# A change to a kernel

A Trainium2 kernel in Tile. Each change is traced through the code before it is run; then its result is given, and at the end why.

## The inputs

From the reference program:

~~~python
D_MODEL = 1024
BATCH = 1
SEQ = 1024
DEPTH = 1
N_META = 16
HGRN_HEAD_V = 128
HGRN_WIDTH = D_MODEL // 2
HGRN_HEADS = HGRN_WIDTH // HGRN_HEAD_V
HGRN_EXPAND = 128
HGRN_KDIM = HGRN_HEADS * HGRN_EXPAND
CHUNK = 64
POOL_WINDOWS = (2, 4, 8, 16)
POOL_GROUPS = len(POOL_WINDOWS)
POOL_WIDTH = D_MODEL // 2
POOL_GROUP_DIM = POOL_WIDTH // POOL_GROUPS
D_FF = 2816
CONV_WIDTH = 3
EPS = 1e-6
LOG_FLOOR = 1e-30
SPLITS = (HGRN_KDIM, HGRN_KDIM, HGRN_WIDTH, HGRN_WIDTH, POOL_WIDTH, D_MODEL, D_MODEL)
IN_COLS = sum(SPLITS)
kernel_name = "hybrid_hgrn2_pool_convffn_trunk"
_drawn_inputs = setup_inputs
def setup_inputs(seed: int = 0) -> dict:
    key = jax.random.key(seed)
    ks = jax.random.split(key, 24)
    nrm = lambda k, shape, s: jax.random.normal(k, shape, jnp.float32) * s
    gain = lambda k, shape: 1.0 + nrm(k, shape, 0.05)
    return {
        "x": nrm(ks[0], (BATCH, SEQ, D_MODEL), 1.0),
        "meta_tokens": nrm(ks[1], (N_META, D_MODEL), 1.0),
        "mix_norm_pre": gain(ks[2], (DEPTH, D_MODEL)),
        "mix_norm_post": gain(ks[3], (DEPTH, D_MODEL)),
        "w_in": nrm(ks[4], (DEPTH, D_MODEL, IN_COLS), D_MODEL ** -0.5),
        "hgrn_lower_bounds": nrm(ks[5], (DEPTH, HGRN_KDIM), 0.5),
        "hgrn_out_norm": gain(ks[6], (DEPTH, HGRN_WIDTH)),
        "w_branch_hgrn": nrm(ks[7], (DEPTH, HGRN_WIDTH, D_MODEL), HGRN_WIDTH ** -0.5),
        "pool_proj": nrm(ks[8], (DEPTH, POOL_GROUPS, POOL_GROUP_DIM, POOL_GROUP_DIM), POOL_GROUP_DIM ** -0.5),
        "pool_scale": gain(ks[9], (DEPTH, POOL_WIDTH)),
        "w_branch_pool": nrm(ks[10], (DEPTH, POOL_WIDTH, D_MODEL), POOL_WIDTH ** -0.5),
        "w_out": nrm(ks[11], (DEPTH, D_MODEL, D_MODEL), D_MODEL ** -0.5),
        "ffn_norm_pre": gain(ks[12], (DEPTH, D_MODEL)),
        "ffn_norm_post": gain(ks[13], (DEPTH, D_MODEL)),
        "ffn_w_gate": nrm(ks[14], (DEPTH, D_MODEL, D_FF), D_MODEL ** -0.5),
        "ffn_w_up": nrm(ks[15], (DEPTH, D_MODEL, D_FF), D_MODEL ** -0.5),
        "ffn_conv_w": nrm(ks[16], (DEPTH, CONV_WIDTH, D_FF), CONV_WIDTH ** -0.5),
        "ffn_conv_b": nrm(ks[17], (DEPTH, D_FF), 0.02),
        "ffn_w_down": nrm(ks[18], (DEPTH, D_FF, D_MODEL), D_FF ** -0.5),
    }
def setup_inputs(seed=0):
    import zlib
    import numpy as np
    out = dict(_drawn_inputs(seed))
    spreads = {}
    factors = {'ffn_conv_b': 4.908}
    for name, (base, spread) in spreads.items():
        noise = np.random.default_rng([zlib.crc32(name.encode()), seed]).standard_normal(out[name].shape)
        drawn = base * np.exp(spread * noise) if base else spread * noise
        out[name] = __import__('jax').numpy.asarray(drawn.astype(out[name].dtype))
    for name, factor in factors.items():
        out[name] = (out[name] * factor).astype(out[name].dtype)
    return out
~~~

## The kernel

This version passes the check below. Parts that the changes do not touch are left out, as marked.

~~~python
from contextlib import ExitStack
import concourse.bass as bass
import concourse.tile as tile
from concourse import mybir
from concourse.masks import make_identity
from concourse._compat import with_exitstack
F32 = mybir.dt.float32
F32R = mybir.dt.float32r
U8 = mybir.dt.uint8
AF = mybir.ActivationFunctionType
ALU = mybir.AluOpType
P = 128
D = 1024
SEQ = 1024
NM = 16
L = SEQ + NM
KD = D // P
HALO = 2
T0 = NM - HALO
TQ = L - T0
CW = TQ // 3
TILES = ((0, 1), (2, 3, 4), (5, 6, 7))
KS = (range(8), range(7, -1, -1), range(8))
LAST = 2
LATE_ON_POOL = tuple(HALO + i * P for i in (4, 5, 6))
SEAM = (("W", "W", "W", "W", "W", "W", "0.take", "1.take 0.add W 0.square m.join 0.norm 1.add 1.square 1.norm"),
        ("", "0.feat | W 1.load", "W 1.feat m.joined m.take", "W m.add m.square", "W m.norm", "W", "m.feat 2.take 2.add", "2.square 3.take 2.norm 3.add", "W 3.square 4.take 3.norm 4.add 4.square 4.norm"),
        ("2.load", "W 2.feat", "W", "3.feat W quarters", "4.feat W 4.sums 4.t2 4.neg", "W 4.t1 4.b22",
         "5.take 4.d3 5.add 4.t3", "5.square 6.take 5.norm 6.add 4.t4", ""))
SEAM4 = ("6.square 5.feat 7.take 6.norm 7.add", "7.square 5.sums 7.norm", "6.feat 5.t2 5.neg 6.sums", "", "7.feat 6.t2 6.neg 7.sums", "7.t2 5.t1 6.t1", "", "7.neg 7.t1 5.b22", "6.b22 5.d3 6.d3 7.b22", "5.t3 7.d3 6.t3 7.t3 5.t4 6.t4 7.t4")
HEADS = 4
NCH = 8
FF = 2816
KF = FF // P
POOL_WINDOWS = (2, 4, 8, 16)
EPS = 1e-6
LOG_FLOOR = 1e-30
KT = 6
HT = 514
HN = HT - HALO
HP = 528
HO = 16 - HALO
EARLY = 4
EARLY_G = 2
SUMS_AT = {5: (2,), 6: (2, 1), 8: (3,), 9: (1, 3), 10: (1, 4), 11: (4, 0), 12: (0, 0)}
FM_SLOTS = 26
LP = 1088
U0 = LP - L
# ... lines 49 to 59 stand in the diff
@with_exitstack
def trunk_kernel(ctx: ExitStack, tc: tile.TileContext, x, meta_tokens, mix_norm_pre,
                 mix_norm_post, w_in, hgrn_lower_bounds, hgrn_out_norm, w_branch_hgrn,
                 pool_proj, pool_scale, w_branch_pool, w_out, ffn_norm_pre, ffn_norm_post,
                 ffn_w_gate, ffn_w_up, ffn_conv_w, ffn_conv_b, ffn_w_down, out):
    nc = tc.nc
    act, dve, pool_e, pe = nc.scalar, nc.vector, nc.gpsimd, nc.tensor
    cnt = [0]
    const = ctx.enter_context(tc.tile_pool(name="const", bufs=1))
    upool = ctx.enter_context(tc.tile_pool(name="upool", bufs=2))
    wst = ctx.enter_context(tc.tile_pool(name="wst", bufs=3))
    PSUM = bass.MemoryType.PSUM
    stage = {}
    def open_pool(key, bufs, space=bass.MemoryType.SB):
        stage[key] = ExitStack()
        cnt[0] += 1
        stage[key, "p"] = stage[key].enter_context(
            tc.tile_pool(name=f"{key}{cnt[0]}", bufs=bufs, space=space, reuse_waits="tile"))
    def close_pool(*keys):
        for key in keys:
            stage[key].close()
    dram = ctx.enter_context(tc.tile_pool(name="dram", bufs=1, space=bass.MemoryType.DRAM))
    def nm(s):
        cnt[0] += 1
        return f"{s}_{cnt[0]}"
    def slot(n, dtype=F32, name="s"):
        return stage["fm", "p"].tile([P, n], dtype, tag="fm", name=nm(name), padded_shape=[P, LP])
    def ubig(dtype, name, n=KD * LP):
        return upool.tile([P, n], dtype, tag="u", name=nm(name), padded_shape=[P, KD * LP])
    def bank(name="ps"):
        return stage["ps", "p"].tile([P, 512], F32, tag="ps", name=nm(name))
    def pair(name):
        return stage["pf", "p"].tile([P, 1024], F32, tag="pf", name=nm(name))
    def pair_banks(name="pt"):
        t = pair(name)
        return t[:, :512], t[:, 512:]
    def wraw_tile():
        return wst.tile([P, 1024], F32, tag="wraw", name=nm("wraw"), bufs=NRAW)
    def small(shape, name, tag, bufs=4):
        return sm.tile(shape, F32, tag=tag, name=nm(name), bufs=bufs)
    def rr(a):
        return a.bitcast(F32)
    open_pool("fm", FM_SLOTS)
    stage["sm"] = ExitStack()
    sm = stage["sm"].enter_context(tc.tile_pool(name="sm", bufs=4))
    open_pool("ps", 8, PSUM)
    eps_t = const.tile([P, 1], F32, name="eps_t")
    dve.memset(eps_t, EPS)
    act.activation(small([P, 1], "std", "ns"), eps_t, AF.Sqrt)
    ident = const.tile([P, P], F32, name="ident")
    make_identity(nc, ident)
    onesm = slot(P, name="onesm")
    pool_e.memset(onesm, 1.0 / P)
    onesr = const.tile([P, P], F32R, name="onesr")
    pool_e.tensor_copy(onesr, onesm)
    def gain_bc(src, name):
        t = slot(D, name=name)
        nc.sync.dma_start(t, src[0].partition_broadcast(P))
        return t
    def wsplit(src, n_k, n_c, eng=dve):
        raw = wst.tile([P, n_k * n_c], F32, tag="wraw", name=nm("wraw"), bufs=NRAW, padded_shape=[P, 1024])
        stage["load"] = nc.sync.dma_start(raw.rearrange("p (k c) -> p k c", k=n_k), src)
        hi = wst.tile([P, n_k * n_c], F32R, tag="whi", name=nm("whi"), padded_shape=[P, 1024])
        lo = wst.tile([P, n_k * n_c], F32R, tag="wlo", name=nm("wlo"), padded_shape=[P, 1024])
        act.copy(hi, raw)
        eng.tensor_tensor(lo, raw, rr(hi), ALU.subtract)
        return [(hi.rearrange("p (k c) -> p k c", k=n_k), lo.rearrange("p (k c) -> p k c", k=n_k))]
    def wsplit2(*srcs):
        raw, (hi, lo) = wraw_tile(), (wst.tile([P, 1024], F32R, tag=t, name=nm(t)) for t in ("whi", "wlo"))
        views = [[t[:, i * 512 : (i + 1) * 512].rearrange("p (k c) -> p k c", k=4) for t in (raw, hi, lo)] for i in range(2)]
        for (r, _, _), src in zip(views, srcs):
            stage["load"] = nc.sync.dma_start(r, src)
        act.copy(hi, raw)
        dve.tensor_tensor(lo, raw, rr(hi), ALU.subtract)
        return [(h, l) for _, h, l in views]
    class Loader:
        def __init__(self, srcs, get=wsplit):
            self.srcs, self.get, self.got, self.at = srcs, get, [], 0
            self.ahead()
        def ahead(self):
# ... lines 140 to 148 left out
        pe.matmul(ps, ahi, bhi, start=first, stop=False)
        pe.matmul(ps, ahi, blo, start=False, stop=False)
        pe.matmul(ps, alo, bhi, start=False, stop=last)
# ... lines 152 to 158 left out
        whi, wlo = ws
# ... lines 160 to 170 left out
        for (lo, n), ps in zip(chunks, banks):
# ... lines 172 to 174 left out
    class Strassen:
        ORDER = ("P1", "P2", "P6", "P5", "P3", "P7", "P4")
        MOVING = dict(P1="b11", P2="b21", P3="b22", P4="t4", P5="t1", P6="t2", P7="t3")
        SECOND = ("P3", "P5", "P7")
        def __init__(self, units, run, early, quarters, base, halo, put, whole):
# ... lines 180 to 185 left out
            for u in run:
                self.seq += [(u, p) for p in self.ORDER if u >= early or p not in ("P1", "P2")]
            self.got, self.at, self.kept, self.begun = [], 0, [], {}
        def ahead(self, n):
            while len(self.got) < min(len(self.seq), self.at + n):
                i = len(self.got)
                if i % 2 == 0 and i // 2 < len(self.kept):
                    parts_, tags = self.kept[i // 2]
                    both = [wst.tile([P, 1024], F32R, tag=t, name=nm(t), bufs=NRAW) for t in tags]
                    for t, src in zip(both, parts_):
                        self.loaded = nc.sync.dma_start(rr(t), src)
# ... lines 197 to 200 left out
                    self.hi = wst.tile([P, 1024], F32R, tag="whi", name=nm("whi"))
# ... lines 202 to 205 left out
                act.copy(hi, src)
                (pool_e if 4 <= i < 2 * self.early else dve).tensor_tensor(lo, src, rr(hi), ALU.subtract)
# ... lines 208 to 214 left out
        def load_unit(self, u):
# ... lines 216 to 219 left out
            for h in range(2):
                t = wraw_tile()
                v = t.rearrange("p (k c) -> p k c", k=4)
                self.loaded = nc.sync.dma_start(v, wblock(w, 4 * h, 4, c, 2 * P))
# ... lines 224 to 229 left out
            pool_e.tensor_tensor(s1, a21, a22, ALU.add)
            pool_e.tensor_tensor(s2, s1, a11, ALU.subtract)
            pool_e.tensor_tensor(s3, a11, a21, ALU.subtract)
            pool_e.tensor_tensor(s4, a12, s2, ALU.subtract)
# ... lines 234 to 273 left out
        def first(self, u):
# ... lines 275 to 277 left out
            return (lambda: act.copy(self.p1s[u], self.product(u, "P1")),
# ... lines 279 to 284 left out
        def rest(self, u, between=None, load=None):
# ... lines 286 to 289 left out
            dve.tensor_tensor(u2, u2, self.product(u, "P6"), ALU.add)
# ... lines 291 to 298 left out
            dve.tensor_tensor(own, own, self.product(u, "P7"), ALU.add)
# ... lines 300 to 302 left out
            if load is not None:
                self.load_unit(load)
            self.put(u, 1, 0, u2, x4)
            self.whole(u, 1)
        def finish(self, at=0):
# ... lines 308 to 321 left out
    def put(q, src, d, eng, bq=None):
        for (ks, hi), (_, lo) in zip(parts(q + "h", d, bq or fq), parts(q + "l", d, bq or fq)):
            act.copy(hi, src[:, ks])
            eng.tensor_tensor(lo, src[:, ks], rr(hi), ALU.subtract)
    def row_rstd(ssq, rows, tag):
        std = small([P, 1], "std", tag + "s")
        act.activation(std[:rows], ssq[:rows], AF.Sqrt, bias=eps_t[:rows], scale=1.0 / D)
        rstd = small([P, 1], "rstd", tag + "r")
        dve.reciprocal(rstd[:rows], std[:rows])
        return rstd
    def norm_steps(row, rows, gbc):
        ssq = small([P, 1], "ssq", "nq")
# ... lines 334 to 343 left out
    def feature_steps(un, rows, uhi, ulo, t_at, more=None):
        for j in range(2):
# ... lines 346 to 351 left out
            act.copy(h, src)
# ... lines 353 to 362 left out
    WIN = w_in[0]
    CQ, CF, CI, CG, CV, CA, CB = 0, 512, 1024, 1536, 2048, 2560, 3584
# ... lines 365 to 384 left out
    for at, n, src in ((0, 3 * KF, ffn_conv_w[0].rearrange("j (f p) -> (j f) p", p=P)),
                       (3 * KF, KF, ffn_conv_b[0].rearrange("(f p) -> f p", p=P)),
                       (4 * KF, HEADS, hgrn_lower_bounds[0].rearrange("(h p) -> h p", p=P)),
                       (4 * KF + HEADS, HEADS, hgrn_out_norm[0].rearrange("(h p) -> h p", p=P)),
                       (4 * KF + 2 * HEADS, HEADS, pool_scale[0].rearrange("(h p) -> h p", p=P))):
# ... lines 390 to 396 left out
    def params():
# ... lines 398 to 408 left out
        dve.tensor_scalar(oml, lb, -1.0, 1.0, ALU.mult, ALU.add)
# ... lines 410 to 414 left out
    def split_wi(raw):
        if len(wi) < 3:
            hi, lo = (wst.tile([P, 1024], F32R, tag=t, name=nm(t)) for t in ("whi", "wlo"))
        else:
            hi, lo = slot(1024, F32R, "wihi"), slot(1024, F32R, "wilo")
        act.copy(hi, raw)
# ... lines 421 to 431 left out
    def v_out(ps, t0):
        if t0 == 0:
            act.copy(vm_hl[: 2 * NM], ps[: 2 * NM, :])
            nc.sync.dma_start(vm_low[:NM], vm_hl[NM : 2 * NM])
        else:
            v = slot(512, name="v")
            act.copy(v, ps)
# ... lines 439 to 454 left out
    def v_feat(i):
        if i < len(vtiles):
            t0, rows = vtiles[i]
            to_features(uns[i], rows, uhi, ulo, t0, sums_of(t0) if t0 >= NM + 5 * P else None)
            if t0 == 0:
                act.copy(um[:, :, :NM], rr(uhi[:, :, :NM]))
                dve.tensor_copy(um[:, :, NM:], rr(ulo[:, :, :NM]))
    vd = dram.tile([NCH, P, 512], F32, name="vscr")
    vmd = dram.tile([NM, 512], F32, name="vmscr")
    um = slot(2 * NM * KD, F32R, "um").rearrange("p (k c) -> p k c", k=KD)
    vm_ = slot(D, name="vm")
    vm_hl, vm_low = vm_[:, :512], vm_[:, 512:]
    LEVELS = (2, 4, 8, 16, 32, 64)
    SB = 32
    masks = {}
    mbase = const.tile([P, SB], U8, name="mbase")
    mtmps = slot(P + len(LEVELS) * P // 2, name="mtmps")
    mtmp = mtmps[:, :P]
    pool_e.memset(mtmp, 1.0)
    pool_e.affine_select(out=mtmp, in_=mtmp, compare_op=ALU.is_ge, fill=0.0, base=0,
                         pattern=[[-2, P // 2], [0, 2]], channel_multiplier=1)
    pool_e.affine_select(out=mtmp, in_=mtmp, compare_op=ALU.is_ge, fill=0.0, base=0,
                         pattern=[[2, P // 2], [1, 2]], channel_multiplier=-1)
    for w in (P // 2, SB):
        pool_e.tensor_tensor(mtmp[:, :w], mtmp[:, :w], mtmp[:, w : 2 * w], ALU.add)
    pool_e.tensor_copy(mbase, mtmp[:, :SB])
    for i, h in enumerate(l for l in LEVELS if l < SB):
        mt = mtmps[:, P + i * P // 2 : P + (i + 1) * P // 2]
        pool_e.memset(mt, 1.0)
        pool_e.affine_select(out=mt, in_=mt, compare_op=ALU.is_ge, fill=0.0, base=0,
                             pattern=[[-2 * h, P // (2 * h)], [0, h]], channel_multiplier=1)
        pool_e.affine_select(out=mt, in_=mt, compare_op=ALU.is_ge, fill=0.0, base=h - 1,
                             pattern=[[2 * h, P // (2 * h)], [0, h]], channel_multiplier=-1)
        for w in (SB, SB // 2):
            pool_e.tensor_tensor(mt[:, :w], mt[:, :w], mt[:, w : 2 * w], ALU.add)
        masks[h] = const.tile([P, SB // 2], U8, name=f"mask{h}")
        pool_e.tensor_copy(masks[h], mt[:, : SB // 2])
    HF = NM + HN
    M0 = 2 * NM
    def V(c, h):
        return heads[h]["v"][:, c * P : (c + 1) * P]
    def u_all(k, lo, n):
        return uhi[:, k, lo : lo + n], ulo[:, k, lo : lo + n]
    def u_q(k, lo, n):
        return uhi[:, k, T0 + lo : T0 + lo + n], ulo[:, k, T0 + lo : T0 + lo + n]
    def blocks(t, lo, h):
        return t[:, lo : NM + L].rearrange("p (b two h) -> p b two h", two=2, h=h)
    heads = [dict() for _ in range(HEADS)]
    def eng(op):
        return pool_e if op in POOLED else dve
    sgs = {}
    fdr, kdr = (dram.tile([HEADS, P, NM + L], F32, name=n) for n in ("fscr", "kscr"))
    kbdr = dram.tile([HEADS, P, SEQ], F32, name="kbscr")
    qdr = dram.tile([HEADS, P, TQ], F32, name="qscr")
    sgd = dram.tile([EARLY_G, P, TQ], F32, name="gscr")
    sgs = {}
    def post_g(h, pg):
        sg = slot(TQ, name="sg")
        for (lo, n), ps in zip(CH_Q, pg):
            act.activation(sg[:, lo : lo + n], ps[:, :n], AF.Sigmoid)
        if h < EARLY_G:
            nc.sync.dma_start(sgd[h], sg)
        else:
            sgs[h] = sg
    def put_f(m, half, g):
        n = HN if half else HF
        both = slot(2 * HP, name="fk")
        f, k = both[:, :n], both[:, HP : HP + n]
        act.activation(f, g, AF.Sigmoid)
        act.activation(k, g, AF.Sigmoid, scale=-1.0)
        dve.tensor_scalar(f, f, oml[:, m : m + 1], lb[:, m : m + 1], ALU.mult, ALU.add)
        dve.tensor_scalar(f, f, LOG_FLOOR, None, ALU.max)
        act.activation(k, k, AF.Copy, scale=oml[:, m : m + 1])
        t0 = NM + (HF if half else 0)
        for t, d in ((f, fdr), (k, kdr)):
            nc.sync.dma_start(d[m][:, t0 : t0 + n], t)
            if not half:
                nc.sync.dma_start(d[m][:, :NM], t[:, :NM])
        f2, k2 = (t[:, n - HN :].rearrange("p (b two) -> p b two", two=2) for t in (f, k))
        kb = g[:, n - HN :]
        b2 = kb.rearrange("p (b two) -> p b two", two=2)
        act.copy(b2[:, :, 0], k2[:, :, 0])
        dve.reciprocal(b2[:, :, 1], f2[:, :, 1])
        dve.tensor_tensor(b2[:, :, 1], b2[:, :, 1], k2[:, :, 1], ALU.mult)
        nc.sync.dma_start(kbdr[m][:, half * HN : half * HN + HN], kb)
# ... lines 540 to 546 stand in the diff
            nc.sync.dma_start(k, kdr[h])
            nc.sync.dma_start(vmeta, vmd[:, h * P : (h + 1) * P])
        yield
        pool_e.memset(f[:, NM - 1 : NM], 1.0)
        pool_e.memset(k[:, NM - 1 : NM], 0.0)
        sc, near = slot(NCH * P, name="sc"), small([P, NCH * SB], "near", "near", 2)
        n3 = near.rearrange("p (c t) -> p c t", c=NCH)
        scm = small([NM, HALO], "scm", "scm", 2)
        pool_e.memset(near, 0.0)
        pool_e.memset(sc, 0.0)
        def grow(lv):
            lo = 0 if lv < NM else M0
            kc, fc, qc, fq_ = blocks(k, lo, lv), blocks(f, lo, lv), blocks(q, M0, lv), blocks(f, M0, lv)
            n, nq = (NM + L - lo) // (2 * lv), SEQ // (2 * lv)
            eng(f"uk{lv}.{h}").tensor_tensor(kc[:, :, 0, :], kc[:, :, 0, :], fc[:, :, 1, :1].to_broadcast([P, n, lv]),
                                             ALU.mult)
            if lv == 1:
                q2 = q[:, M0:].rearrange("p (b two) -> p b two", two=2)
                dve.tensor_tensor(q2, q2, fq_[:, :, 0, :].to_broadcast([P, nq, 2]), ALU.mult)
            else:
                eng(f"uq{lv}.{h}").tensor_tensor(qc[:, :, 1, :], qc[:, :, 1, :],
                                                 fq_[:, :, 0, :1].to_broadcast([P, nq, lv]), ALU.mult)
            dve.tensor_tensor(fc[:, :, 0, :1], fc[:, :, 0, :1], fc[:, :, 1, :1], ALU.mult)
        def level_mm(lv):
            ps = bank("sl")
            for c in range(NCH):
                t = M0 + c * P
                if lv >= SB:
                    for i in range(P // (2 * lv)):
                        s, n = t + 2 * lv * i, 2 * lv * i
                        pe.matmul(ps[n : n + lv, c * lv : (c + 1) * lv], k[:, s : s + lv], q[:, s + lv : s + 2 * lv],
                                  start=True, stop=True)
                    continue
                for n in range(0, P, SB):
                    own = slice(t + n, t + n + SB)
                    rhs = q[:, own].rearrange("p (b two h) -> p b two h", two=2, h=lv)[:, :, 1, :]
                    pe.matmul(ps[n : n + SB, c * SB // 2 : (c + 1) * SB // 2], k[:, own], rhs, start=True, stop=True)
            return ps
        def level_out(lv, ps):
            if lv >= SB:
                o3 = sc.rearrange("p (c t) -> p c t", c=NCH)
# ... lines 588 to 594 stand in the diff
            nb = SB // (2 * lv)
            m4 = masks[lv].rearrange("p (o b h) -> p o b h", o=1, h=lv).to_broadcast([P, NCH, nb, lv])
            dve.copy_predicated(o4, m4, p4)
        q2, f2 = (t[:, M0:].rearrange("p (b two) -> p b two", two=2) for t in (q, f))
        dve.tensor_tensor(q2[:, :, 1], q2[:, :, 1], f2[:, :, 1], ALU.mult)
        ps = bank("sb")
        for c in range(NCH):
            for n in range(0, P, SB):
                own = slice(M0 + c * P + n, M0 + c * P + n + SB)
                pe.matmul(ps[n : n + SB, c * SB : (c + 1) * SB], kb[:, own], q[:, own], start=True, stop=True)
        grow(1)
        dve.copy_predicated(n3, mbase.rearrange("p (o t) -> p o t", o=1).to_broadcast([P, NCH, SB]),
                            ps[:, : NCH * SB].rearrange("p (c t) -> p c t", c=NCH))
        yield
        for lv in LEVELS:
            if lv == NM:
                pm = bank("sm")
                for i in range(HALO):
                    pe.matmul(pm[:NM, i : i + 1], k[:, i * NM : (i + 1) * NM], q[:, NM + T0 + i : NM + T0 + i + 1],
                              start=True, stop=True)
                act.copy(scm, pm[:NM, :HALO])
            ps = level_mm(lv)
            grow(lv)
            level_out(lv, ps)
            if lv == SB // 2:
                for n in range(0, P, SB):
                    act.copy(sc.rearrange("p (c t) -> p c t", c=NCH)[n : n + SB, :, n : n + SB], n3[n : n + SB])
            yield
        heads[h]["v"] = slot(NCH * P, name="vh")
        with tc.issue_after(stage["load"].ins):
            nc.sync.dma_start(heads[h]["v"].rearrange("p (c v) -> p c v", c=NCH),
                              vd[:, :, h * P : (h + 1) * P].rearrange("c p v -> p c v"))
        kt = slot(NCH * P, name="kt")
        for j in range(2):
            pt = bank("pt")
            for i in range(4):
                t = M0 + (4 * j + i) * P
                pe.transpose(pt[:, i * P : (i + 1) * P], k[:, t : t + P], ident)
            act.copy(kt[:, j * 512 : (j + 1) * 512], pt)
        pm = bank("pt")
        pe.transpose(pm[:NM, :P], k[:, NM:M0], ident)
        ktm = small([NM, P], "ktm", "ktm", 2)
        act.copy(ktm, pm[:NM, :P])
        yield
        st = slot(NCH * P, name="st")
        ps = bank("ds")
        pe.matmul(ps[:, :P], ktm, vmeta, start=True, stop=True)
        act.copy(st[:, :P], ps[:, :P])
        for j in range(2):
            ps = bank("ds")
            cs = [c for c in range(4 * j, 4 * j + 4) if c < NCH - 1]
            for c in cs:
                i = c - 4 * j
                pe.matmul(ps[:, i * P : (i + 1) * P], kt[:, c * P : (c + 1) * P], V(c, h), start=True, stop=True)
            for c in cs:
                i, t = c - 4 * j, M0 + c * P
                dve.scalar_tensor_tensor(st[:, (c + 1) * P : (c + 2) * P], st[:, c * P : (c + 1) * P],
                                         f[:, t : t + 1], ps[:, i * P : (i + 1) * P], ALU.mult, ALU.add)
        yield
        o, rs = slot(TQ, name="o"), slot(TQ, name="rs")
        if h < EARLY_G:
            sgs[h] = slot(TQ, name="sg")
            with tc.issue_after(stage["load"].ins):
                nc.sync.dma_start(sgs[h], sgd[h])
        pm = bank("po")
        pe.matmul(pm[:, :HALO], vmeta, scm, start=True, stop=True)
        act.copy(o[:, :HALO], pm[:, :HALO])
        for j in range(2):
            ps = bank("po")
            for i in range(4):
                c = 4 * j + i
                t = M0 + c * P
                pe.matmul(ps[:, i * P : (i + 1) * P], V(c, h), sc[:, c * P : (c + 1) * P], start=True, stop=False)
                pe.matmul(ps[:, i * P : (i + 1) * P], st[:, c * P : (c + 1) * P], q[:, t : t + P],
                          start=False, stop=True)
            act.copy(o[:, HALO + j * 512 : HALO + (j + 1) * 512], ps)
        act.activation(rs, o, AF.Square)
        rh, rl = split(rs, "r", eng(f"rsl.{h}"))
        yield
        for lo, n in CH_Q:
            ps = bank("ms")
            pe.matmul(ps[:, :n], onesr, rh[:, lo : lo + n], start=True, stop=False)
            pe.matmul(ps[:, :n], onesr, rl[:, lo : lo + n], start=False, stop=True)
            act.activation(rs[:, lo : lo + n], ps[:, :n], AF.Ln, bias=eps_t)
        act.activation(rs, rs, AF.Exp, scale=-0.5)
        dve.scalar_tensor_tensor(o, o, ong[:, h : h + 1], rs, ALU.mult, ALU.mult)
        eng(f"osg.{h}").tensor_tensor(o, o, sgs[h], ALU.mult)
        heads[h] = dict(o=o)
    pooled, pin = {}, {}
    phi, plo = [None] * HEADS, [None] * HEADS
    def post_pv(g, pv):
        w = POOL_WINDOWS[g]
        vp, s1 = slot(L, name="vp"), slot(L, name="s1")
        s2 = slot(L, name="s2") if w > 2 else None
        for (lo, n), ps in zip(CH_ALL, pv):
            act.copy(vp[:, lo : lo + n], ps[:, :n])
        cur, step = vp, 1
        bufs = [s1, s2]
        while step < w:
# ... lines 694 to 700 stand in the diff
        w = POOL_WINDOWS[g]
        cur, vp = pooled[g]
        if w > T0 + 1:
            c1 = small([P, 1], "c1", "c1", 2)
            dve.tensor_reduce(c1, vp[:, 0 : T0 + 1], mybir.AxisListType.X, ALU.add)
            dve.tensor_scalar(cur[:, T0 : T0 + 1], c1, float(w) / (T0 + 1), None, ALU.mult)
        dve.scalar_tensor_tensor(cur[:, T0:L], cur[:, T0:L], 1.0 / w, vp[:, T0:L], ALU.mult, ALU.subtract)
        pin[g] = split(cur[:, T0:L], "pl")
    def split(src, name, eng=dve):
        hi, lo_ = slot(TQ, F32R, name + "h"), slot(TQ, F32R, name + "l")
        act.copy(hi, src)
        eng.tensor_tensor(lo_, src, rr(hi), ALU.subtract)
        return hi, lo_
    def post_pp(g, pp):
        a, b_ = slot(TQ, F32R, "phi"), slot(TQ, F32R, "plo")
        for (lo, n), ps in zip(CH_Q, pp):
            act.activation(a[:, lo : lo + n], ps[:, :n], AF.Copy, scale=psc[:, g : g + 1])
            dve.scalar_tensor_tensor(b_[:, lo : lo + n], ps[:, :n], psc[:, g : g + 1], rr(a[:, lo : lo + n]),
                                     ALU.mult, ALU.subtract)
        phi[g], plo[g] = a, b_
    sas, sbs, z = {}, {}, {}
    sd = dram.tile([2 * KD, P, TQ], F32, name="sscr")
    GUNITS = [(k, j) for j in range(2) for k in "FQ"] + [(k, j) for k in "AB" for j in range(KD // 2)]
    def ghalo(u):
        return NM if GUNITS[u][0] == "F" else HALO
    def put_gate(u, i, h, a, b, c=None):
        kind, j = GUNITS[u]
        m, n = 2 * j + i, ghalo(u) + HN
        at = slice(n, n + HN) if h else slice(0, n)
        g = slot(at.stop - at.start, name="sg")
        dve.tensor_tensor(g, a, b, ALU.add)
        if c is not None:
            dve.tensor_tensor(g, g, c, ALU.add)
        if kind == "F":
            put_f(m, h, g)
            return
        if kind != "Q":
            act.activation(g, g, AF.Sigmoid)
        to = dict(Q=qdr, A=sd, B=sd)[kind]
        nc.sync.dma_start(to[m + (KD if kind == "B" else 0), :, at], g)
    def load_gate(d, b, m):
        d[m] = slot(TQ, name="sa")
        with tc.issue_after(stage["load"].ins):
            nc.sync.dma_start(d[m], sd[b * KD + m])
    def post_branch(d, m, qa):
        for (lo, n), ps in zip(CH_Q, qa):
            dve.tensor_tensor(d[m][:, lo : lo + n], d[m][:, lo : lo + n], ps[:, :n], ALU.mult)
    ahl = {}
    def a_x(k, lo, n):
        return ahl[k][0][:, lo : lo + n], ahl[k][1][:, lo : lo + n]
    def p_x(k, lo, n):
        return phi[k][:, lo : lo + n], plo[k][:, lo : lo + n]
    jobs = []
    def job(kind, i):
        if kind == "G":
            return (wblock(WIN, 0, KD, CG + i * P, P), KD, u_q, CH_Q, lambda r: post_g(i, r))
        if kind == "PV":
            return (wblock(WIN, 0, KD, CV + i * P, P), KD, u_all, CH_ALL, lambda r: post_pv(i, r))
        if kind == "PP":
            return (pool_proj[0, i].rearrange("(k c) d -> c k d", k=1), 1,
                    lambda k, lo, n: (pin[i][0][:, lo : lo + n], pin[i][1][:, lo : lo + n]), CH_Q,
                    lambda r: post_pp(i, r))
        if kind == "BA":
            return (wblock(w_branch_hgrn[0], 0, HEADS, i * P, P), HEADS, a_x, CH_Q, lambda r: post_branch(sas, i, r))
        return (wblock(w_branch_pool[0], 0, HEADS, i * P, P), HEADS, p_x, CH_Q, lambda r: post_branch(sbs, i, r))
    UP0 = EARLY
    BEGUN = [(e, p) for es in ((0, 1), (2, 3, UP0)) for p in ("P1", "P2") for e in es]
    KEPT = BEGUN + [(u, p) for u in (0, UP0) for p in Strassen.ORDER[2:]]
    kept = [[dram.tile([P, 1024], F32, name=f"kept{t}{h}") for h in "hl"] for t in range(len(KEPT) // 2)]
    def keep(*what, lo=None):
        tiles_ = [wst.tile([P, 1024], F32R, tag="whi", name=nm("whi"))]
        tiles_.append(wst.tile([P, 1024], F32R, tag="wlo", name=nm("wlo")) if lo is None else lo)
        at = [KEPT.index(key) for key, _ in what]
        for i, (_, src) in enumerate(what):
            hi, lo = (t[:, i * 512 : (i + 1) * 512].rearrange("p (k c) -> p k c", k=4) for t in tiles_)
            if isinstance(src, tuple):
                for a, op, b in src:
                    dve.tensor_tensor(rr(lo), rr(lo) if a is None else a, rr(lo) if b is None else b, op)
                src = rr(lo)
            act.copy(hi, src)
# ... lines 781 to 793 left out
        raw = wst.tile([P, 1024], F32R, tag="wraw", name=nm("wraw"), bufs=NRAW)
# ... lines 795 to 797 left out
    def keep_unit(u, w):
# ... lines 799 to 807 left out
        ADD, SUB = ALU.add, ALU.subtract
# ... lines 809 to 815 left out
    order = ORDER.split()
# ... lines 817 to 826 left out
    def halo_sums(bq, d):
        for h in "hl":
            for ks, t in parts("t2" + h, d, bq):
                act.copy(t, rr(bq["b11" + h][0][:, ks, d]))
        n = d.stop - d.start
        t4 = small([P, 4 * n], "t4", f"t4{n}", 1).rearrange("p (k t) -> p k t", k=4)
        dve.tensor_tensor(t4, rr(bq["b21h"][0][:, :, d]), rr(bq["b11h"][0][:, :, d]), ALU.subtract)
        dve.tensor_tensor(t4, t4, rr(bq["b11l"][0][:, :, d]), ALU.subtract)
        dve.tensor_tensor(t4, t4, rr(bq["b21l"][0][:, :, d]), ALU.add)
        put("t4", t4, d, dve, bq)
    def gate_steps(d):
# ... lines 838 to 847 left out
        else:
# ... lines 849 to 851 left out
            dve.tensor_tensor(t1, t1, t2, ALU.add)
            dve.tensor_tensor(t2, b22h, t1, ALU.subtract)
            dve.tensor_tensor(t2, t2, b22l, ALU.add)
# ... lines 855 to 860 left out
        dve.tensor_tensor(t2, t2, b21l, ALU.add)
# ... lines 862 to 866 left out
    gates = Strassen([(WIN, dict(F=CF, Q=CQ, A=CA, B=CB)[k] + 2 * P * j) for k, j in GUNITS], range(len(GUNITS)),
# ... lines 868 to 870 left out
    with tc.manual_schedule(engines={E.Activation, E.DVE, E.PE}):
# ... lines 872 to 905 left out
        for i in range(2, len(vtiles)):
# ... lines 907 to 921 left out
            if i == len(vtiles) - 1:
                with tc.issue_after(loaded_row[-1].ins):
# ... lines 924 to 927 left out
        gates.load_first(0)
        gates.load_first(1)
        gates.ahead(2)
        for h in range(EARLY_G):
# ... lines 932 to 939 left out
            if h == 0:
                dve.tensor_tensor(vm_hl[:NM], vm_hl[:NM], vm_low[:NM], ALU.add)
                nc.sync.dma_start(vmd, vm_hl[:NM])
                gates.load_first(2)
                gates.ahead(4)
# ... lines 945 to 948 left out
        gates.load_first(3)
        for e in range(0, EARLY, 2):
            p = gates.start_pair(e)
# ... lines 952 to 955 left out
    gates.finish()
# ... lines 957 to 964 left out
    def split_z(c, k):
# ... lines 966 to 969 left out
        act.copy(zh, z[k][:, a : a + n])
        dve.tensor_tensor(zl, z[k][:, a : a + n], rr(zh), ALU.subtract)
        if c == 0:
            zm = zc[:, 2 * n :]
            act.copy(zm[:, :HALO], z[k][:, :HALO])
# ... lines 975 to 978 left out
    gens, after, halves_of = {}, {}, {}
    for kind, i in order:
# ... lines 981 to 986 left out
        if kind == "sa":
            ahl[i] = split(heads[i]["o"], "a")
# ... lines 989 to 1015 left out
        after[kind, i] = post(banks)
        if kind == "BA":
            dve.tensor_tensor(sas[i], sas[i], sbs[i], ALU.add)
# ... lines 1019 to 1041 left out
        hi, lo = (wst.tile([P, D], F32R, tag=t, name=nm(t)) for t in ("whi", "wlo"))
# ... lines 1043 to 1045 left out
    def wo_split(c, k, raw, hi, lo):
        act.copy(hi, raw)
        if c == 0:
            pool_e.tensor_tensor(lo, raw, rr(hi), ALU.subtract)
            pool_e.dma_start(wlos[k], rr(lo))
# ... lines 1051 to 1084 left out
        return slot(n, name=nm(name))
    def to_quarters(un, t_at, n, pt, eng):
# ... lines 1087 to 1091 left out
        if t_at < HT:
            src = pt.rearrange("p (j k t) -> p j k t", j=2, k=4) if n == P else pt.rearrange("p j (k t) -> p j k t", k=4)
            hi, lo = (v1.rearrange("p (j h) k t -> p h j k t", h=2)[:, h, :, :, HO + t_at : HO + t_at + n] for h in range(2))
            act.copy(hi, src)
# ... lines 1096 to 1102 left out
        act.copy(both, pt)
# ... lines 1104 to 1106 left out
        neg, t4 = lambda: negdiff(pool_e, t2, t2, "b21", d), lambda: put("t4", t2, d, pool_e if t_at < HT + P else dve)
# ... lines 1108 to 1115 left out
    def negdiff(eng, dst, src, q, d):
        eng.tensor_tensor(dst, rr(fq[q + "h"][0][:, :, d]), src, ALU.subtract)
        eng.tensor_tensor(dst, rr(fq[q + "l"][0][:, :, d]), dst, ALU.add)
# ... lines 1119 to 1124 left out
        (whi, wlo), (zh, zl) = w, z_at[c * KD + at][:2]
# ... lines 1126 to 1136 left out
    class Row:
        def __init__(self, t0, n, x_):
            self.t0, self.n, self.x, self.todo = t0, n, x_, {}
        def join(self):
            both, self.low = slot(D, name="pmh"), slot(D, name="pml")
            act.copy(both[: 2 * HALO], self.x[: 2 * HALO])
            nc.sync.dma_start(self.low[:HALO], both[HALO : 2 * HALO])
            self.x = both
        def joined(self):
            dve.tensor_tensor(self.x[:HALO], self.x[:HALO], self.low[:HALO], ALU.add)
        def take(self):
            n = self.n
            self.m, self.ssq = slot(D, name="m1"), small([P, 1], "ssq2", "mq", 6)
# ... lines 1150 to 1152 left out
        def root(self, n, tag):
            self.std = small([P, 1], "std", tag + "s")
            act.activation(self.std[:n], self.ssq[:n], AF.Sqrt, bias=eps_t[:n], scale=1.0 / D)
        def scale(self, n, tag):
            rstd = small([P, 1], "rstd", tag + "r")
            dve.reciprocal(rstd[:n], self.std[:n])
            return rstd[:n]
        def add(self):
            m, n = self.m, self.n
            self.root(n, "m")
            dve.scalar_tensor_tensor(m[:n], m[:n], self.scale(n, "m"), rows.pop(self.t0)[:n], ALU.mult, ALU.add)
            nc.sync.dma_start(hs[self.t0 : self.t0 + n, :], m[:n])
        def square(self):
            n, self.ssq, self.un = self.n, small([P, 1], "ssq", "nq"), slot(D, name="un")
# ... lines 1167 to 1171 left out
        def feat(self):
            self.todo = to_quarters(self.un, self.t0, self.n, pair("pt"), pool_e if self.t0 in LATE_ON_POOL else dve)
# ... lines 1174 to 1179 left out
    def store_y(m):
        y, k = ya_[m], m % KH
        s3 = slot(512, name="ys")
        pool_e.tensor_tensor(s3, y[:, 0], y[:, 1], ALU.add)
# ... lines 1184 to 1186 left out
        else:
            nc.sync.dma_start(ysum[k][:, 6], y[:, 0])
            nc.sync.dma_start(ysum[k][:, 2], y[:, 1])
            pool_e.dma_start(ysum[k][:, 1:4:2], y[:, 1:2].to_broadcast([P, 2, 512]), accum_op=ALU.add)
            pool_e.dma_start(ysum[k][:, 5], s3, accum_op=ALU.add)
    def sum_w(k):
        up_, dn = (WD[(KH * j + k) * P : (KH * j + k + 1) * P].rearrange("p (j c) -> p j c", j=2) for j in range(2))
        with tc.issue_after(ffn.loaded.ins):
# ... lines 1195 to 1199 left out
    def add_later(all_=False):
        tick[0] += 1
        for e in [e for e in later if all_ or e[0] <= tick[0]]:
            later.remove(e)
            pool_e.dma_start(e[1], e[2], accum_op=ALU.add)
# ... lines 1205 to 1212 left out
    def conv(m):
# ... lines 1214 to 1216 left out
        dve.tensor_scalar(a, g[:, 2 : 2 + SEQ], cvw[:, 2, m : m + 1], cvb[:, m : m + 1], ALU.mult, ALU.add)
        for j in (1, 0):
            dve.scalar_tensor_tensor(a, g[:, j : j + SEQ], cvw[:, j, m : m + 1], a, ALU.mult, ALU.add)
        act.activation(a, a, AF.Gelu_apprx_tanh)
    def put_ffn(u, i, h, a, b, c=None):
# ... lines 1222 to 1224 left out
        dve.tensor_tensor(d, a, b, ALU.add)
        if c is not None:
            dve.tensor_tensor(d, d, c, ALU.add)
# ... lines 1228 to 1268 left out
            y, w = wst.tile([P, 1024], F32, tag="whi", name=nm("yt")), wraw_tile()
# ... lines 1270 to 1277 left out
    def cut(hi, lo, src):
        act.copy(hi, src)
# ... lines 1280 to 1300 left out
    def step(c, at, *first):
# ... lines 1302 to 1311 left out
    def run(*steps):
        for s_ in steps:
            i, what = s_.split(".") if "." in s_ else ("", s_)
# ... lines 1315 to 1317 left out
            elif what == "load":
# ... lines 1319 to 1323 left out
    with tc.manual_schedule(engines={E.PE, E.Activation, E.DVE, E.Pool}):
        for i in (1, "m", 0):
            R[i] = Row(0 if i == "m" else HALO + i * P, HALO if i == "m" else P, pair("pm"))
        for c in range(3):
            for at in range(KD - LAST):
                first_, _, then_ = SEAM[c][at].rpartition("|")
                step(c, at, *first_.split())
                run(*then_.split())
# ... lines 1332 to 1337 left out
            for n_, i in enumerate(TILES[c]):
# ... lines 1339 to 1349 left out
                run(*SEAM[c][KD - LAST + n_].split())
        ffn.lead, ffn.whole_pair = 3, True
        x = {}
        def first(e):
# ... lines 1354 to 1356 left out
            act.copy(ffn.p1s[e], x[e][:, o : o + n])
        def second(e):
# ... lines 1359 to 1361 left out
            act.copy(d, x[e][:, o : o + n])
            if e == UP0:
                ffn.begun[e] = (lambda: mul_up(e, 2 * UNITS[e][0], 0, d),)
        for (e, p), more in zip(BEGUN, SEAM4):
            (first if p == "P1" else second)(e)
            run(*more.split())
# ... lines 1368 to 1382 left out
    def multiply(banks, ops, first, last, tiles=range(NT)):
# ... lines 1384 to 1395 left out
        held[k] = (hi[:, :512], lo[:, :512]), (hi[:, 512:], lo[:, 512:])
    items = [(s_, k) for s_ in range(3) for k in range(KH)]
    held = {}
# ... lines 1399 to 1408 left out
    def half_norm(src, t, j):
        act.activation(junk, src, AF.Square, accum_out=ssq4[:, j, t : t + 1])
        dve.tensor_tensor(src, src, g4[:, j * 512 : (j + 1) * 512], ALU.mult)
        if j == 1:
            dve.tensor_scalar(ssq4[:, 1, t : t + 1], ssq4[:, 1, t : t + 1], 1.0 / D, EPS, ALU.mult, ALU.add)
    def finish(t, left, right):
        std = small([P, 1], "std", "fstd")
        act.activation(std, ssq4[:, 0, t : t + 1], AF.Sqrt, bias=ssq4[:, 1, t : t + 1], scale=1.0 / D)
        rstd = small([P, 1], "rstd", "frstd")
        dve.reciprocal(rstd, std)
        row = hrow[t]
        for j, src in enumerate((left, right)):
            n = slice(j * 512, (j + 1) * 512)
            dve.scalar_tensor_tensor(row[:, n], src, rstd, row[:, n], ALU.mult, ALU.add)
            nc.sync.dma_start(out[0, t * P : (t + 1) * P, n], row[:, n])
    early = [(k, True) for k in list(range(KT, KH - 2)) + list(range(KT))]
    def leave(s_, pa, pb):
        for t in range(NT):
            if s_ == 0:
                act.copy(c11[t], pa[t])
                dve.tensor_copy(c12[t], pb[t])
            elif s_ == 1:
                act.copy(c21[t], pa[t])
                dve.tensor_tensor(u2[t], pb[t], c11[t], ALU.subtract)
            else:
                dve.scalar_tensor_tensor(c22[t], c12[t], -1.0, pa[t], ALU.mult, ALU.subtract)
                dve.tensor_tensor(c21[t], c21[t], pa[t], ALU.add)
# ... lines 1436 to 1462 left out
    for n, k in enumerate(range(KT, KH)):
        if n == 0:
            prep_last(KH - 2, False)
            for t in range(NT):
                dve.tensor_tensor(c12[t], c12[t], pb[t], ALU.add)
# ... lines 1468 to 1507 left out
~~~

## The check

Each version is built for the chip and then run in the instruction-level simulator with its race detector on. The run must end, and the outputs must be finite and agree with the reference within bounds. A version can fail by a data race, a semaphore race, a deadlock, NaN or inf, wrong values, a read of memory that it has not written, or a refusal by the build. The simulator fills memory that was never written with NaN and refuses most reads of bytes that still belong to an earlier tile. Tile gives a tile its slot at its first write; tiles of one tag take their slots in the order in which the code first writes them, while other ready work may be reordered; a deadlock over slots is found when the kernel is built.

## Change 1, to the kernel above

~~~diff
--- before.py
+++ after.py
@@ -49,11 +49,10 @@
 NRAW = 3
 ZA = 4
 AHEAD = 3
-ORDER = ("h0 h1 PVa0 h0 h1 PVb0 h0 h1 h0 PVa1 h1 h0 sp0 PVb1 h1 h0 h1 PVa2 sp1 h0 h1 PVb2 h0 h1 h2 h0 PVa3 sp2 h1 h0 h1 h3 "
-         "PVb3 h0 h1 h2 Ga2 sp3 h0 h1 h2 h3 Gb2 h2 h3 sa0 PP0 PP1 h2 h3 Ga3 h2 h3 h2 Gb3 h3 h2 h3 PP2 PP3 h2 h3 sa1 h2 h3 w0 w1 "
-         "BB0 w4 h2 h3 w4 BB1 h2 h3 BB2 sa2 h3 BB3 w5 BB4 sa3 w4 w5 BB5 w5 BB6 BB7 w5 BA0 w2 BA1 w3 BA2 BA4 BA3 BA5 BA6 BA7")
-POOLED = ("uk1.0 uk1.1 uk1.2 uk1.3 wBA2 wBA6 wBA7 wBB2 wPP2 wPV0 wPV1 wPV2 wPV3 wG2 wG3 "
-          "rsl.0").split()
+ORDER = ("h0 h1 PV0 PVa1 h0 h1 PVb1 h0 h1 PVa2 h0 h1 PVb2 sp0 h0 h1 PVa3 sp1 h0 h1 PVb3 h0 h1 h2 Ga2 sp2 h0 h1 h3 Gb2 sp3 "
+         "h0 h1 Ga3 h2 h0 h1 Gb3 h3 h0 h1 h2 PP0 PP1 h3 h0 h1 h2 h3 PP2 PP3 h2 h3 w0 w1 BB0 w4 h2 h3 w4 BB1 sa0 sa1 h2 h3 BB2 h2 h3 "
+         "BB3 w5 h2 h3 BB4 w4 w5 h2 h3 BB5 w5 h2 h3 BB6 h2 h3 BB7 w5 sa2 sa3 BA0 w2 BA1 w3 BA2 BA4 BA3 BA5 BA6 BA7")
+POOLED = ()
 TRUNC = False
 CH_ALL = [(0, 348), (348, 346), (694, 346)]
 CH_Q = [(0, CW), (CW, CW), (2 * CW, CW)]
@@ -540,7 +539,7 @@
     def head_steps(h):
         f, k, kb, q = slot(NM + L, name="f"), slot(NM + L, name="k"), slot(NM + L, name="kb"), slot(NM + L, name="q")
         vmeta = small([NM, P], "vmeta", "vmeta", 2)
-        with tc.issue_after(stage["load"].ins):
+        with tc.issue_after((stage["load"] if h >= 2 else gates.loaded).ins):
             nc.sync.dma_start(f, fdr[h])
             nc.sync.dma_start(q[:, NM + T0 :], qdr[h])
             nc.sync.dma_start(kb[:, M0:], kbdr[h])
@@ -588,7 +587,7 @@
                 p3 = ps[:, : NCH * lv].rearrange("p (c h) -> p c h", c=NCH)
                 for i in range(P // (2 * lv)):
                     n = 2 * lv * i
-                    dve.tensor_copy(o3[n : n + lv, :, n + lv : n + 2 * lv], p3[n : n + lv])
+                    act.copy(o3[n : n + lv, :, n + lv : n + 2 * lv], p3[n : n + lv])
                 return
             o4 = near.rearrange("p (c b two h) -> p c b two h", c=NCH, two=2, h=lv)[:, :, :, 1, :]
             p4 = ps[:, : NCH * SB // 2].rearrange("p (c b h) -> p c b h", c=NCH, h=lv)
@@ -694,7 +693,7 @@
             nxt = bufs[0]
             bufs = bufs[::-1]
             a = 2 * step - 1
-            pool_e.tensor_tensor(nxt[:, a:L], cur[:, a:L], cur[:, a - step : L - step], ALU.add)
+            dve.tensor_tensor(nxt[:, a:L], cur[:, a:L], cur[:, a - step : L - step], ALU.add)
             cur, step = nxt, 2 * step
         pooled[g] = (cur, vp)
     def pool_split(g):
~~~

### Trace

1. The hunks, in the diff's order.
   - `ORDER` is rewritten. It moves the emission points of head steps (`h`), pool projections (`PV`), `sp`, `G`, `PP`, `BB`, `sa` and `w`, so it moves first writes of tags "fm" (26 slots) and "ps" (8 banks).
   - `POOLED = ()` sends every `eng(...)` operation to `dve`.
   - `head_steps` for h < 2 hangs its loads on `gates.loaded` instead of `stage["load"]`.
   - In `level_out`, lv >= 32, `act.copy` replaces `dve.tensor_copy` from bank "sl" to `sc`.
   - In `post_pv` the window adds move from Pool to `dve`, on slots `vp`, `s1`, `s2`.

2. Are the generators still driven to their end? `head_steps` yields after the loads, after the "sb" product, after each of 6 levels, after `kt`, after `st` and after `rs`: 11 yields, 12 resumes. New `ORDER`, h0 and h1: 8 in the first line and 4 in the second, 12. h2: 1 in the first line, then after Ga3, before PP0, before PP2, after PP3, after w4, after sa1 and after BB2 (8 in all), then after BB3, BB4, BB5 and BB6: 12. h3 also has 12. Each `sa` follows its head's twelfth resume. `sp0` to `sp3` follow PV0, PVb1, PVb2 and PVb3, and PP0 to PP3 follow them. Names and data are present.

3. Is the whole token PV0 legal? `job("PV", i)` returns eight k blocks and `CH_ALL`, three chunks of at most 348 fp32 columns, below 512 in a bank. PP and BB already run as whole tokens. The parsing lines are left out, and nothing printed speaks against it.

4. Engine moves. `act.copy` reads PSUM fp32 and writes SBUF at partition start n, for example `o3[0:32, :, 32:64]` for lv 32 and i = 0, with source partitions 0:32. Source and destination start on the same partition. The Trainium skill allows ScalarE reads of PSUM. `post_pv` on VectorE reads two SBUF views that both start at partition 0 and writes another slot: `nxt` differs from `cur`, so there is no overlap of input and output. `bufs[::-1]` alternates s1 and s2, and for w = 2 only s1 is written. These moves close on those lines.

5. `gates.loaded`: `self.loaded` is set in `Strassen.ahead` and `load_unit`, both driven before the head loop, so the attribute exists. The edge orders issue only. The DRAM data `fdr`, `qdr` and `kbdr` are tile-tracked, so the reads still wait for the writes. Closed for these loads.

6. The remaining question is space in "fm": do the moved tokens hold more than 26 slots with none releasable? Per head, from the code:
   - resume 1 takes f, k, kb, q; resume 2 adds sc and the "sb" matmul ends kb; resumes 3 to 8 hold f, k, q, sc, 4 slots;
   - resume 9 first writes v, then `kt`, and k ends only after the transposes;
   - resume 10 adds st and ends f and kt; resume 11 adds o, rs, rh, rl (and sg when h < 2); after resume 12 only o is left.
   For h >= 2, `sgs[h]` is a slot from Gb until resume 12. Each pool group holds 2: cur/vp, then pin, then phi/plo. phi/plo of all four groups are read by every BB job through `p_x`, so all 8 last to BB7. Each BB i holds `sbs[i]` until `sas[i] += sbs[i]` at BA i. `sa0` and `sa1` turn o into hi and lo, 2 each.

7. First tight place, h0's ninth resume, after sp3: pool 8, sg2 1, h0 4, h1 4, h2 4 (f, k, kb, q), h3 4 = 25. v makes 26 and kt is the 27th. Is this fatal? Other ready work may run ahead: h2's "sb" matmul needs only a bank and frees kb. So it does not close the case by itself; whether it goes on depends on banks held by the `Ga3` half, whose lines are left out.

8. Later place, h2's ninth resume, after `BB3 w5`. Live by then:
   - phi/plo of 4 groups: 8;
   - `sbs[0]` to `sbs[3]`: 4;
   - `ahl[0]`, `ahl[1]`: 4;
   - sgs[2], sgs[3]: 2;
   - h2 after resume 8: f, k, q, sc = 4; h3 after resume 8: 4.
   The total is 26. The next first write is `heads[h]["v"]`, the 27th slot.

9. Can any of the 26 end without a new slot? phi and plo wait for BB7's matmuls. BB4's banks drain only through `post_branch`, which multiplies into `d[m]`, so it needs `sbs[4]`, a slot later than v; three banks a job cannot carry BB4 to BB7 in 8 banks. `sbs[0]` to `sbs[3]` wait for BA0 to BA3, which read `ahl` of all four heads, so h2 and h3 must finish. `ahl[0]` and `ahl[1]` wait for BA7. sgs[2] and sgs[3] wait for resume 12. For h2 and h3: k is read by the transposes and kept until they are done, and even if both heads' transposes went ahead, v comes first in the tag order. With the three `pt` banks filled for h2, k of h2 has no reader left.

10. Step 9 needs a correction there: the transposes write only banks, so k of h2 can end before kt is written, and k of h3 as well. That frees 2. v2 and kt2 take them: 26 again. kt2 ends once the "ds" matmuls have read it, so v3 can follow in its slot. Then kt3 is the next first write, with `sbs[4]` and st2 near it. Live: 8 + 4 + 4 + 2, h2 f, q, sc, v (4), h3 f, q, sc, v (4) = 26. f ends only after the `scalar_tensor_tensor` into st, and q, sc, v only after "po", which reads st. Nothing is releasable, and kt3 and st2 both still need a slot.

11. Does the old order reach the same state? There h2 and h3 take resume 12 before BB2, with phi 8, few `sbs` and the heads down to o. At its BB7 it holds 8 + 8 + 8 = 24, inside 26. The new order overlaps both unfinished heads with the growing `sbs`, so the constant no longer covers it. Lines 957 to 964 could reopen the pool, but nothing printed shows that.

12. Weighing: the engine moves and the load edge close on their lines. The slot cycle at h2/h3 resumes 9 and 10 against `sbs`, phi/plo and `ahl` does not depend on the schedule, since the tag order is the code order. The forecast is a slot deadlock, found when the kernel is built; the earlier squeeze of step 7 may be the place named first.

Verdict before the run: it deadlocks (chance of passing: 13 in 100).

### Result

The version deadlocked.

~~~text
DeadlockException: Deadlock detected!
Tile vmeta_515_4232 (needed by I-4237, InstDMACopy from kernel.py::547) is waiting for a slot of tag 'vmeta' of pool 'sm' (bufs=2); all of that tag's slots are held by vmeta_446_3399, vmeta_451_3409.
Tile st_554_4494 (needed by I-4497, InstTensorCopy from kernel.py::641) is waiting for a slot of tag 'fm' of pool 'fm1' (bufs=26); all of that tag's slots are held by f_442_3395, f_447_3405, f_511_4228, f_523_4308, k_512_4229, k_524_4309, kb_525_4310, kt_542_4393, plh_490_3920, plh_497_4038, plh_519_4278, plh_533_4368, pll_491_3921, pll_498_4039, pll_520_4279, pll_534_4369, q_445_3398, q_450_3408, q_514_4231, q_526_4311, sc_463_3543, sc_467_3588, sc_550_4451, sg_531_4360, vh_535_4372, vh_541_4391.
Tile ds_561_4527 (needed by I-4528, InstMatmult from kernel.py::647) is waiting for a slot of tag 'ps' of pool 'ps432' (bufs=8); all of that tag's slots are held by ds_555_4495, ds_556_4498, ds_557_4507, ds_559_4515, ds_560_4518, pg_547_4410, pg_548_4411, pg_549_4412.
Tile whi_591_4740 (needed by I-4742, InstTensorCopy from kernel.py::123) is waiting for a slot of tag 'whi' of pool 'wst' (bufs=3); all of that tag's slots are held by whi_504_4170, whi_529_4356, whi_563_4572.
Tile wraw_627_5041 (needed by I-5042, InstDMACopy from kernel.py::795) is waiting for a slot of tag 'wraw' of pool 'wst' (bufs=3); all of that tag's slots are held by wraw_590_4738, wraw_598_4764, wraw_620_4952.
If the tiles on a line above must be live at the same time, raise bufs= for their tag or give some of them another tag.
  line 1502, in kernel: with _tile.TileContext(nc, schedule_with_timeline_sim=True) as tc:
~~~

## Trying a fix

Step 7 found this squeeze: `plh`/`pll` 8, `sg_531` 1, h0 with `kt_542` 5, h1 with `vh_541` 4, h2 4, h3 with `kb_525` 4 fill all 26; `st_554` is next. The rewritten `ORDER` must retire heads earlier, which also cures step 10.

~~~diff
--- before.py
+++ after.py
@@ -50,7 +50,7 @@
 ZA = 4
 AHEAD = 3
-ORDER = ("h0 h1 PV0 PVa1 h0 h1 PVb1 h0 h1 PVa2 h0 h1 PVb2 sp0 h0 h1 PVa3 sp1 h0 h1 PVb3 h0 h1 h2 Ga2 sp2 h0 h1 h3 Gb2 sp3 "
-         "h0 h1 Ga3 h2 h0 h1 Gb3 h3 h0 h1 h2 PP0 PP1 h3 h0 h1 h2 h3 PP2 PP3 h2 h3 w0 w1 BB0 w4 h2 h3 w4 BB1 sa0 sa1 h2 h3 BB2 h2 h3 "
-         "BB3 w5 h2 h3 BB4 w4 w5 h2 h3 BB5 w5 h2 h3 BB6 h2 h3 BB7 w5 sa2 sa3 BA0 w2 BA1 w3 BA2 BA4 BA3 BA5 BA6 BA7")
+ORDER = ("h0 h1 PV0 h0 h1 h0 h1 h0 PVa1 h1 h0 sp0 PVb1 h1 h0 h1 PVa2 sp1 h0 h1 PVb2 h0 h1 h2 h0 PVa3 sp2 h1 h0 h1 h3 "
+         "PVb3 h0 h1 h2 Ga2 sp3 h0 h1 h2 h3 Gb2 h2 h3 sa0 PP0 PP1 h2 h3 Ga3 h2 h3 h2 Gb3 h3 h2 h3 PP2 PP3 h2 h3 sa1 h2 h3 w0 w1 "
+         "BB0 w4 h2 h3 w4 BB1 h2 h3 BB2 sa2 h3 BB3 w5 BB4 sa3 w4 w5 BB5 w5 BB6 BB7 w5 BA0 w2 BA1 w3 BA2 BA4 BA3 BA5 BA6 BA7")
 POOLED = ()
 TRUNC = False
~~~

From `PVa1` on, the token order is the one that passed: h0 and h1 reach resume 12 before `Gb2`, and h2 and h3 are finished by `BB3`. The whole `PV0`, the empty `POOLED`, the engine moves and the `gates.loaded` edge stay. `PV0` takes only `vp` and `s1` while two heads hold slots. The remaining risk is that the moved engines or that edge hide a second fault. Chance of passing: 84 in 100.

The patched version passed the check.

The pass, not run on a chip, confirms that the patched `ORDER` cures the fault with the engine moves and the load edge in place. From `PVa1` on it is the old order, so the change's new interleaving is given up, except the whole `PV0`. "h0 with `kt_542` 5, h1 with `vh_541` 4" swaps the heads: `kt_542` was made right after `vh_541`, so h1 has 5 and h0 4.

## Why change 1 failed

Slots and PSUM banks go out in code order, by the check's text and the message, and here the two form one cycle. In the failing `ORDER`, h0 reaches its tenth resume only after `Gb2`, `Ga3` and h2's second resume. The writes of `st` would drain h0's three "ds" banks. Those, two of h1's and the three `pg` banks of the open G3 fill all 8. `ds_561`, h1's last, gets none, so h1's `kt` cannot end and free a slot. h3's "sb" product, which would end its `kb`, comes later in bank order.

The order before the change put h0's resumes 10 and 11 before `Ga2`, and the patched one does so again. By the trace's tally `st` then meets about 20 live slots. `PVa3` is a half job still open there, as `Ga3` was, so the relief is in the slots; how a half job holds its banks stands in left-out lines. The wait for `vmeta` follows from heads that cannot finish: in the patched version that line is unchanged.

On a chip. The build stops while the instructions are being ordered, so no program exists and nothing reaches a chip.

The trace in hindsight. The trace forecast the deadlock but at the wrong place: step 12 put it at "h2/h3 resumes 9 and 10", while the build stopped at h0's tenth. Step 12 did allow that the squeeze of step 7 might be named first, and the stop is close to that place.

Step 7 came nearest with its 25, but "kt is the 27th" is false. The transposes end h0's k, so `kt` gets a slot. The tile short of one is `st`, after h2's `sc`.

Step 11, "h2 and h3 take resume 12 before BB2", is false for h3. Its twelfth follows `BB2 sa2`, in the first kernel and in the patched version.

Steps 8 to 10, on the later squeeze, are not run: the failing version stopped before it, and the patched version does not form that state. Step 7 left open the banks of `Ga3`, whose lines are left out, and the message settles that: three `pg` banks stay held.

To carry over. When an emission order for interleaved generators changes, tally slots and PSUM banks together at each first write, including banks held by half-finished jobs such as `Ga3`. Start with the earliest head that still has tiles to allocate.
